# A change to a kernel

A Trainium2 kernel in Tile. Each change is traced through the code before it is run; then its result is given, and at the end why.

## The inputs

From the reference program:

~~~python
D_MODEL = 2048
BATCH = 1
SEQ = 512
DEPTH = 1
DEC_BATCH = 8
DEC_SEQ = 16
PAST_LEN = 512
CHUNK = 64
QBLOCK = 128
HEAD_DIM = 128
SB_HEADS = 6
BAND_HEADS = 6
MEM_HEADS = 4
SB_WIDTH = SB_HEADS * HEAD_DIM
BAND_WIDTH = BAND_HEADS * HEAD_DIM
MEM_WIDTH = MEM_HEADS * HEAD_DIM
N_MEM = 256
BAND_LEFT_CHUNKS = 8
BAND_ROWS = BAND_LEFT_CHUNKS * CHUNK
MAX_REL = 256
IN_WIDTH = 4 * SB_WIDTH + 4 * BAND_WIDTH + 2 * MEM_WIDTH + 3 * D_MODEL
RMS_EPS = 1e-6
NEG_INF = -1e30
kernel_name = "sandwich_gated_stickbreak_chunkband_stream_step"
_drawn_inputs = setup_inputs
def setup_inputs(seed: int = 0) -> dict:
    key = jax.random.key(seed)
    ks = jax.random.split(key, 24)
    nrm = lambda k, shape, scale: jax.random.normal(k, shape, jnp.float32) * scale
    band_rows = min(BAND_ROWS, PAST_LEN)
    return {
        'x_prompt': nrm(ks[0], (BATCH, SEQ, D_MODEL), 1.0),
        'x_sample': nrm(ks[1], (DEC_BATCH, DEC_SEQ, D_MODEL), 1.0),
        'cache_sb_k': nrm(ks[2], (DEPTH, DEC_BATCH, PAST_LEN, SB_HEADS, HEAD_DIM), 1.0),
        'cache_sb_v': nrm(ks[3], (DEPTH, DEC_BATCH, PAST_LEN, SB_HEADS, HEAD_DIM), 1.0),
        'cache_band_k': nrm(ks[4], (DEPTH, DEC_BATCH, band_rows, BAND_HEADS, HEAD_DIM), 1.0),
        'cache_band_v': nrm(ks[5], (DEPTH, DEC_BATCH, band_rows, BAND_HEADS, HEAD_DIM), 1.0),
        'cache_mem_k': nrm(ks[6], (DEPTH, DEC_BATCH, N_MEM, MEM_HEADS, HEAD_DIM), 1.0),
        'cache_mem_v': nrm(ks[7], (DEPTH, DEC_BATCH, N_MEM, MEM_HEADS, HEAD_DIM), 1.0),
        'mem_prompt': nrm(ks[8], (BATCH, N_MEM, D_MODEL), 1.0),
        'g_pre': 1.0 + nrm(ks[9], (DEPTH, D_MODEL), 0.02),
        'w_in': nrm(ks[10], (DEPTH, D_MODEL, IN_WIDTH), D_MODEL ** -0.5),
        'rel_bias': nrm(ks[11], (DEPTH, BAND_HEADS, 2 * MAX_REL + 1), 0.1),
        'g_mem': 1.0 + nrm(ks[12], (DEPTH, D_MODEL), 0.02),
        'w_mem_kv': nrm(ks[13], (DEPTH, D_MODEL, 2 * MEM_WIDTH), D_MODEL ** -0.5),
        'w_up_sb': nrm(ks[14], (DEPTH, SB_WIDTH, D_MODEL), SB_WIDTH ** -0.5),
        'w_up_band': nrm(ks[15], (DEPTH, BAND_WIDTH, D_MODEL), BAND_WIDTH ** -0.5),
        'w_up_mem': nrm(ks[16], (DEPTH, MEM_WIDTH, D_MODEL), MEM_WIDTH ** -0.5),
        'w_out': nrm(ks[17], (DEPTH, D_MODEL, D_MODEL), D_MODEL ** -0.5),
        'g_post': 1.0 + nrm(ks[18], (DEPTH, D_MODEL), 0.02),
    }
def setup_inputs(seed=0):
    import zlib
    import numpy as np
    out = dict(_drawn_inputs(seed))
    spreads = {}
    factors = {'rel_bias': 4.855, 'g_mem': 2.902, 'g_post': 4.021}
    for name, (base, spread) in spreads.items():
        noise = np.random.default_rng([zlib.crc32(name.encode()), seed]).standard_normal(out[name].shape)
        drawn = base * np.exp(spread * noise) if base else spread * noise
        out[name] = __import__('jax').numpy.asarray(drawn.astype(out[name].dtype))
    for name, factor in factors.items():
        out[name] = (out[name] * factor).astype(out[name].dtype)
    return out
~~~

## The kernel

This version passes the check below. Parts that the changes do not touch are left out, as marked.

~~~python
from contextlib import ExitStack
import concourse.bass as bass
import concourse.tile as tile
from concourse import mybir
from concourse.masks import make_identity
from concourse._compat import with_exitstack
F32 = mybir.dt.float32
F32R = mybir.dt.float32r
AF = mybir.ActivationFunctionType
ALU = mybir.AluOpType
AX = mybir.AxisListType
PSUM = bass.MemoryType.PSUM
DRAM = bass.MemoryType.DRAM
P = 128
D = 2048
KB = D // P
KH = KB // 2
TP = 512
NB = 8
TS = 16
NT = TP + NB * TS
HF = NT // 2
PAST = 512
NMEM = 256
REL = 256
EXT = 656
EPS = 1e-6
NEG = -1e30
SCALE = 128.0 ** -0.5
B = dict(wr=3, wh=4, wl=4, kc=2, kt=4, vc=8, b=2, e=2, raw=1, q=1, k=1, v=1, wt=1)
BESIDE = 24
PACE = 8
FIRST = 4
ORDER = (0, 6, 1, 12, 2, 7, 3, 13, 4, 8, 5, 14, 9, 15, 10, 11)
C_SB, C_BD, C_MM, C_GATE = 0, 3072, 6144, 7168
# ... lines 36 to 43 left out
):
    nc = tc.nc
    PE, ACT, DVE, POOL, SP = nc.tensor, nc.scalar, nc.vector, nc.gpsimd, nc.sync
    KQ = SP
    x_p = x_prompt[0]
    x_s = x_sample.rearrange("b t d -> (b t) d")
    w_in, w_kv, w_o = w_in[0], w_mem_kv[0], w_out[0]
    pw = ctx.enter_context(tc.tile_pool(name="pw", bufs=2))
    const = ctx.enter_context(tc.tile_pool(name="const", bufs=1))
    xs = ExitStack()
    xpool = xs.enter_context(tc.tile_pool(name="xpool", bufs=1, side="right", reuse_waits="tile"))
    dpool = ctx.enter_context(tc.tile_pool(name="dpool", bufs=1, space=DRAM))
    ident = const.tile([P, P], F32, name="ident")
    make_identity(nc, ident)
    msb = const.tile([P, P], F32, name="msb")
    nsb = const.tile([P, P], F32, name="nsb")
    mbd = const.tile([P, P], F32, name="mbd")
    xq = [[None, None], [None, None]]
    for i, j in ((0, 0), (0, 1), (1, 0), (1, 1)):
        xq[i][j] = tuple(xpool.tile([P, KH, HF], F32R, name=f"x{n}{i}{j}") for n in "hl")
    rext_d = dpool.tile([6, EXT], F32, name="rext_d")
    kv_d = dpool.tile([NMEM, 1024], F32, name="kv_d")
    st_d = [dpool.tile([P, TS + 512], F32, name=f"st_d{h}") for h in range(6)]
    keys_d = [dpool.tile([P, NB, (NMEM if i >= 12 else PAST)], F32, name=f"keys_d{i}") for i in range(16)]
    osg_d = [dpool.tile([P, NT], F32, name=f"osg_d{i}") for i in range(16)]
    b12_d = dpool.tile([P, KH, HF], F32, name="b12_d")
    raw_d = [[dpool.tile([P, NT], F32, name=f"raw_d{n}_{h}") if n in (0, 3) or n == 1 and h < 12 else None for h in range(16)]
             for n in range(4)]
    nat_d = [[dpool.tile([NT, P], F32, name=f"nat_d{n}_{h}") for h in range(12)] for n in range(2)]
    sig_d = [dpool.tile([P, NT], F32, name=f"sig_d{i}") for i in range(3 * KB)]
    def ext_ap(h, off, dims):
        t = rext_d[h:h + 1, off:off + 1]
        return bass.AP(tensor=t.tensor, offset=t.offset, ap=dims)
    def rows_of(prompt, sample, t):
        return prompt[t * P:(t + 1) * P] if t < 4 else sample
    def by_stream(ap):
        return ap.rearrange("p (a j i) -> p j a i", a=2, i=TS)
    def by_group(ap):
        return ap.rearrange("p (j a i) -> p j a i", a=2, i=TS)
    def split(hi, lo, src):
        ACT.copy(hi, src)
        DVE.tensor_tensor(lo, src, hi.bitcast(F32), op=ALU.subtract)
    class Slab:
        def __init__(self, tiles, step):
            self.tiles, self.step = tiles, step
        def __getitem__(self, at):
            return self.tiles[at[1] // self.step][:, at[1] % self.step]
    def parts_of(srcs, pool=None, bufs=None):
        hs, ls = [], []
        for src in srcs:
            shape = list(src.shape)
            wh = (pool or pw).tile(shape, F32R, tag="wh", name="wh", bufs=bufs or B["wh"])
            wl = (pool or pw).tile(shape, F32R, tag="wl", name="wl", bufs=bufs or B["wl"])
            split(wh, wl, src)
            hs.append(wh)
            ls.append(wl)
        step = srcs[0].shape[1]
        return Slab(hs, step), Slab(ls, step)
    def load_w(src, shape, pool=None, bufs=None):
        raw = pw.tile(shape, F32, tag="wr", name="wr", bufs=B["wr"])
        SP.dma_start(raw, src)
        step = 512 // shape[2]
        return parts_of([raw[:, k:min(k + step, shape[1])] for k in range(0, shape[1], step)], pool, bufs)
    def rms_scale(ss, pool, tag):
        t = pool.tile([P, 4], F32, tag=tag, name=tag)
        v, s, r, q = (t[:, i:i + 1] for i in range(4))
        DVE.tensor_scalar(v, ss, 1.0 / D, EPS, op0=ALU.mult, op1=ALU.add)
        ACT.activation(s, v, AF.Sqrt)
        DVE.reciprocal(r, s)
        DVE.tensor_tensor(q, r, r, op=ALU.mult)
        DVE.tensor_tensor(q, q, v, op=ALU.mult)
        DVE.tensor_scalar(q, q, -0.5, 1.5, op0=ALU.mult, op1=ALU.add)
        DVE.tensor_tensor(r, r, q, op=ALU.mult)
        return r
    def last_on(engine):
        return next(i for i in reversed(nc.cur_bb.bb.instructions) if i.engine == engine.engine)
    last_mm, back = None, False
    psx = ExitStack()
    ps_acc = psx.enter_context(tc.tile_pool(name="ps_acc", bufs=2, space=PSUM))
    ps_a = psx.enter_context(tc.tile_pool(name="ps_a", bufs=4, space=PSUM))
    def bank(name, own=False):
        return ps_a.tile([P, 512], F32, tag="ps" if own else "pa", name=name, bufs=1 if own else 3)
    def mm3(out, ah, al, bh, bl, start, stop):
        PE.matmul(out, ah, bh, start=start, stop=False)
        PE.matmul(out, ah, bl, start=False, stop=False)
        PE.matmul(out, al, bh, start=False, stop=stop)
# ... lines 130 to 143 left out
    def proj(*args):
        for _ in proj_steps(*args):
            pass
    def x_proj_steps(col, acc):
        nonlocal last_mm, back
        steps, back = proj_steps(w_in, col, KB, x_src, acc, 8, back), False
        for _ in range(KB // 4):
            with tc.issue_after(last_mm or last_on(PE)):
                next(steps)
            last_mm = last_on(PE)
            yield
    def x_src(k):
        h, l = ([xq[k // KH][j][n][:, k % KH] for j in range(2)] for n in range(2))
        return h, l
    def new_acc():
        return ps_acc.tile([P, 2, 512], F32, tag="acc", name="acc")
    def halves(t):
        return t.rearrange("p (s n) -> p s n", s=2)
    with ExitStack() as m0:
        pm = m0.enter_context(tc.tile_pool(name="pm", bufs=1))
        rb = pm.tile([6, 2 * REL + 1], F32, name="rb")
        rext = pm.tile([6, EXT], F32, name="rext")
        def sumsq(xr):
            junk = pm.tile([P, D], F32, tag="junk", name="junk")
            ss = pm.tile([P, 1], F32, tag="ss", name="ss", bufs=2)
            ACT.activation(junk, xr, AF.Square, accum_out=ss)
            return ss
        def raw_rows():
            return pm.tile([P, D], F32, tag="xr", name="xr", bufs=4)
        gm = pm.tile([KB, P], F32, name="gm")
        SP.dma_start(gm, g_mem.rearrange("l (k p) -> (l k) p", p=P))
        grow = pm.tile([1, D], F32, name="grow")
        SP.dma_start(grow, g_pre[0:1, :])
        ones = pm.tile([1, P], F32, name="ones")
        POOL.memset(ones, 1.0)
        mem = [raw_rows() for _ in range(2)]
        def load_mem(q):
            for t in range(2):
                SP.dma_start(mem[t][:, q * 512:(q + 1) * 512], mem_prompt[0, t * P:(t + 1) * P, q * 512:(q + 1) * 512])
# ... lines 183 to 185 left out
        gT = pm.tile([P, KB], F32, name="gT")
        DVE.tensor_copy(gT, tp[:, :KB])
        mh = pm.tile([P, KB, NMEM], F32R, name="mh")
        ml = pm.tile([P, KB, NMEM], F32R, name="ml")
        def mem_blocks(k0):
            tp = bank("tp", k0 % 8 == 6).rearrange("p (k n) -> p k n", k=2)
            for kk in range(2):
                k = k0 + kk
                for t in range(2):
                    PE.transpose(tp[:, kk, t * P:(t + 1) * P], mem[t][:, k * P:(k + 1) * P], ident)
                g = gT[:, k:k + 1]
                ACT.activation(mh[:, k], tp[:, kk], AF.Copy, scale=g)
                DVE.scalar_tensor_tensor(ml[:, k], tp[:, kk], g, mh[:, k].bitcast(F32),
                                         op0=ALU.mult, op1=ALU.subtract)
        mtmp = pm.tile([P, P], F32, tag="junk", name="mtmp")
        POOL.memset(mtmp, 1.0)
        POOL.affine_select(mtmp, mtmp, pattern=[[-TS, NB], [-1, TS]], compare_op=ALU.is_gt,
                           fill=0.0, base=0, channel_multiplier=1)
        POOL.affine_select(mtmp, mtmp, pattern=[[TS, NB], [0, TS]], compare_op=ALU.is_ge,
                           fill=0.0, base=TS - 1, channel_multiplier=-1)
# ... lines 206 to 208 left out
        ntmp = pm.tile([P, P], F32, tag="junk", name="ntmp")
# ... lines 210 to 215 left out
        gbx = pm.tile([P, D], F32, name="gbx")
        mr = []
        def mem_rms():
            for t in range(2):
                mr.append(rms_scale(sumsq(mem[t]), pm, f"rsm{t}"))
        xrs = []
        def load_x(t):
            xrs.append(raw_rows())
            SP.dma_start(xrs[t], rows_of(x_p, x_s, t))
# ... lines 225 to 239 left out
        def load_bias():
            SP.dma_start(rb, rel_bias[0])
            DVE.tensor_copy(rext[:, 0:384], rb[:, 129:513])
            DVE.tensor_copy(rext[:, 384:EXT], rb[:, 512:513].to_broadcast([6, EXT - 384]))
            POOL.dma_start(rext_d, rext)
            for h in range(6):
                POOL.dma_start(st_d[h].rearrange("(b t) n -> b t n", t=TS),
                               ext_ap(h, 112, [[0, NB], [1, TS], [1, TS + 512]]))
        extra = {}
        def spread_g():
            for n in range(4):
                t = bank("gb", n == 3)
                PE.matmul(t, ones, grow[:, n * 512:(n + 1) * 512], start=True, stop=True)
                ACT.copy(gbx[:, n * 512:(n + 1) * 512], t)
        for at, f in (*((0, lambda q=q: load_mem(q)) for q in range(1, 4)), (2, spread_g),
                      *((at, lambda t=t: load_x(t)) for t, at in enumerate((4, 5, 7, 8, 9))), (6, mem_rms),
                      *((at, lambda t=t: norm_x(t)) for t, at in enumerate((5, 6, 8, 9, 10))), (15, load_bias)):
            extra.setdefault(at, []).append(f)
        for cb in range(2):
# ... lines 259 to 271 left out
            kv = pm.tile([P, 2, 512], F32, tag="kv", name="kv")
# ... lines 273 to 276 left out
    stg = ctx.enter_context(tc.tile_pool(name="stg", bufs=3))
    def zero_padded(nkb):
        qm = pa.tile([P, 4, 64], F32, name=f"qm{nkb}")
        wTm = pa.tile([P, nkb, 4, 64], F32, name="wTm")
        for t in (qm, wTm):
            POOL.memset(t, 0.0)
        return qm, wTm
    def masked(t, lead):
        ap = t[:, 0, 0, 0:TS] if lead else t[:, 0, 0:TS]
        part = list(ap.ap[0])
        n = (lead or 1) * 4
        return bass.AP(tensor=ap.tensor, offset=ap.offset, ap=[part, [64, n], [48, 2], [1, TS]])
    def ins_of(x):
        return x.ins if hasattr(x, "ins") else x
    def interleave(*gens):
        gens = list(gens)
        while gens:
            for g in list(gens):
                try:
                    next(g)
                except StopIteration:
                    gens.remove(g)
    def loaded(n, h):
        t = pa.tile([P, NT], F32, tag=f"l{n}", name=f"l{n}")
        SP.dma_start(t, raw_d[n][h])
        return t
    def head_g(h):
        sg = pa.tile([P, NT], F32, tag="sg", name="sg", bufs=2)
        SP.dma_start(sg, raw_d[3][h])
        return sg
    def split_q(t, need_new=True):
        qh = pa.tile([P, TP], F32R, tag="qh", name="qh")
        ql = pa.tile([P, TP], F32R, tag="ql", name="ql")
        split(qh, ql, t[:, :TP])
        qr = None
        if need_new:
            qr = pa.tile([P, P], F32, tag="qr", name="qr")
            ACT.copy(by_group(qr), by_stream(t[:, TP:]))
        DVE.tensor_copy(masked(qm, 0), by_stream(t[:, TP:]))
        return qh, ql, qr
    def split_v(nat):
        vh = pa.tile([P, 4, P], F32R, tag="vh", name="vh")
        vl = pa.tile([P, 4, P], F32R, tag="vl", name="vl")
        n = nat.shape[1]
        split(vh[:, :n], vl[:, :n], nat)
        return vh, vl
    def w_tiles():
        return (pa.tile([P, 1024], F32R, tag="wth", name="wth", bufs=B["wt"]), pa.tile([P, 1024], F32R, tag="wtl", name="wtl", bufs=B["wt"]))
    def causal_prompt(q, k, v, sg, kind, strip):
        qh, ql, kh, kl, vh, vl = *q, *k, *v
        def weights(qb):
# ... lines 328 to 332 left out
            b = pa.tile([P, NT], F32, tag="b", name="b", bufs=B["b"])
            if kind == "sb":
                e = pa.tile([P, NT], F32, tag="e", name="e", bufs=B["e"])
# ... lines 336 to 346 left out
        def tiles(pair):
            w = [t.rearrange("p (k n) -> p k n", n=256) for t in w_tiles()]
            for t in w:
                POOL.memset(t[:, 2 * pair + 1, 0:P].bitcast(F32), 0.0)
            return w
        def turn(w, qb, b):
            tp = bank("tp")
            for kb in range(qb + 1):
                PE.transpose(tp[:, kb * P:(kb + 1) * P], b[:, kb * P:(kb + 1) * P], ident)
            c = slice(qb % 2 * P, (qb % 2 + 1) * P)
            split(w[0][:, :qb + 1, c], w[1][:, :qb + 1, c], tp[:, :(qb + 1) * P].rearrange("p (k n) -> p k n", n=P))
        def values(w, pair):
            o = bank("o")
            nkb = 2 * pair + 2
            for kb in range(nkb):
                mm3(o[:, :256], vh[:, kb], vl[:, kb], w[0][:, kb], w[1][:, kb], kb == 0, kb == nkb - 1)
            c = slice(pair * 256, pair * 256 + 256)
            DVE.tensor_tensor(sg[:, c], o[:, :256], sg[:, c], op=ALU.mult)
# ... lines 365 to 382 left out
    def stick(b, e, n):
        DVE.tensor_tensor_scan(e[:, 0:n][:, ::-1], e[:, 0:n][:, ::-1], e[:, 0:n][:, ::-1], 1.0,
                               op0=ALU.mult, op1=ALU.bypass)
        DVE.tensor_tensor(b[:, 0:n - 1], b[:, 0:n - 1], e[:, 1:n], op=ALU.mult)
    def softmax(p, s, scale=1.0):
        t = pa.tile([P, 3], F32, tag="sm", name="sm", bufs=4)
        DVE.tensor_reduce(t[:, 0:1], s, op=ALU.max, axis=AX.X, negate=True)
        if scale != 1.0:
            DVE.tensor_scalar(t[:, 0:1], t[:, 0:1], scale, None, op0=ALU.mult)
        ACT.activation(p, s, AF.Exp, bias=t[:, 0:1], scale=scale, accum_out=t[:, 1:2])
        DVE.reciprocal(t[:, 2:3], t[:, 1:2])
        DVE.tensor_scalar(p, p, t[:, 2:3], None, op0=ALU.mult)
    def mem_prompt_att(q, k, v, sg):
        qh, ql, kh, kl, vh, vl = *q, *k, *v
        wth, wtl = (t.rearrange("p (k n) -> p k n", n=512) for t in w_tiles())
        def turn(qb, b):
            tp = bank("tp")
            for kb in range(2):
                PE.transpose(tp[:, kb * P:(kb + 1) * P], b[:, kb * P:(kb + 1) * P], ident)
            c = slice(qb * P, (qb + 1) * P)
            split(wth[:, :, c], wtl[:, :, c], tp[:, :NMEM].rearrange("p (k n) -> p k n", n=P))
        for qb in range(4):
# ... lines 405 to 409 left out
            b = pa.tile([P, NT], F32, tag="b", name="b", bufs=B["b"])[:, :NMEM]
# ... lines 411 to 418 left out
    def sample_score(ck, qr, kr, kind, strips, left):
        nc_ = ck.shape[2]
        new = kind != "mm"
        def load_k(b):
            t = pa.tile([P, 32, 32], F32, tag="kc", name="kc", bufs=B["kc"])[:, :2 * nc_ // 32]
            t = t.rearrange("p c i -> p (c i)")
            SP.dma_start(t.rearrange("p (b n) -> p b n", b=2), ck[:, b:b + 2])
            return t
        s = bank("s", True)
        for par in range(2):
            kts = []
            for j in range(0, 4, 2):
                kc = load_k(4 * par + j)
                for h in range(2):
                    kt = pa.tile([P, TP], F32, tag="kt", name="kt", bufs=B["kt"])[:, :nc_]
# ... lines 434 to 436 left out
            def score(j):
                return PE.matmul(s[32 * j:32 * j + 32, :nc_], qm[:, j, par * 32:par * 32 + 32], kts[j],
                                 start=par == 0, stop=par == 1, tile_position=(0, 32 * j))
# ... lines 440 to 443 left out
        at = "b" if kind == "sb" else "e"
        b = pa.tile([P, NT], F32, tag=at, name=at, bufs=B[at])[:, :NT if new else nc_]
# ... lines 446 to 448 left out
        if kind == "sb":
            e = pa.tile([P, NT], F32, tag="e", name="e", bufs=B["e"])
# ... lines 451 to 463 left out
    def sample_out(cv, vn, sg, left, head):
# ... lines 465 to 468 left out
        for b_ in range(NB):
            t = pa.tile([P, 4, P], F32, tag="vc", name="vc", bufs=B["vc"])[:, :nkb]
# ... lines 471 to 477 left out
        if new:
            t2 = bank("t2")
            PE.transpose(t2[:, :P], b[:, TP:], ident)
            wn = pa.tile([P, P], F32, tag="wn", name="wn")
# ... lines 482 to 495 left out
        on = pa.tile([P, P], F32, tag="on", name="on")
# ... lines 497 to 503 left out
    def tokens(t):
        return t.rearrange("l b t h e -> (l b t) h e")
    def causal_head(i):
        kind, h = ("sb", i) if i < 6 else ("bd", i - 6)
        cv = (cache_sb_v, cache_band_v)[i // 6]
        kp, vp, ks, vs = (tokens(t)[:, h] for t in ((sbk_p, sbv_p, sbk_s, sbv_s), (bdk_p, bdv_p, bdk_s, bdv_s))[i // 6])
        strip, strips = None, None
        if kind == "bd":
            strip = pa.tile([P, 512], F32, tag="strip", name="strip")
            SP.dma_start(strip, ext_ap(h, 0, [[1, P], [1, 512]]))
            st = pa.tile([P, TS + 512], F32, tag="st1", name="st1")
            SP.dma_start(st, st_d[h])
            st2 = pa.tile([P, P], F32, tag="st2", name="st2")
# ... lines 517 to 522 left out
        nat = pa.tile([P, 4, P], F32, tag="nat", name="nat")
        SP.dma_start(nat, nat_d[1][i][:TP].rearrange("(t p) e -> p t e", p=P))
        POOL.dma_start(vp.rearrange("(t p) e -> p t e", p=P), nat)
        vn = pa.tile([P, P], F32, tag="vn", name="vn", bufs=2)
# ... lines 527 to 531 left out
        kh = pa.tile([P, TP], F32R, tag="kh", name="kh")
        kl = pa.tile([P, TP], F32R, tag="kl", name="kl")
# ... lines 534 to 536 left out
        kn = pa.tile([P, P], F32, tag="knT", name="knT")
# ... lines 538 to 542 left out
    def mem_head(h):
        vn = pa.tile([P, 4, P], F32, tag="nat", name="vnm")[:, :2]
        kn = pa.tile([P, NT], F32, tag="l2", name="knm")[:, :NMEM].rearrange("p (t e) -> p t e", t=2)
# ... lines 546 to 552 left out
        qh, ql, _ = split_q(qt, False)
        kh = pa.tile([P, TP], F32R, tag="kh", name="kh")[:, :NMEM]
        kl = pa.tile([P, TP], F32R, tag="kl", name="kl")[:, :NMEM]
# ... lines 556 to 562 left out
    tpool = gs.enter_context(tc.tile_pool(name="tpool", bufs=1, reuse_waits="tile"))
    def operand(n, pool):
        return tuple(pool.tile([P, KH, HF], F32R, name=f"t{c}{n}") for c in "hl")
    def put_sig(i, sig, queue=ACT):
        queue.dma_start(sig_d[i], sig)
    def gate_steps(i, queue=ACT):
        acc = new_acc()
        yield from x_proj_steps(C_GATE + i * P, acc)
        sig = stg.tile([P, NT], F32, tag="sig", name="sig")
        ACT.activation(halves(sig), acc[:, :, :HF], AF.Sigmoid)
        put_sig(i, sig, queue)
    t2, t1 = operand(2, tpool), operand(1, tpool)
    tpool2 = gs.enter_context(tc.tile_pool(name="tpool2", bufs=1, reuse_waits="tile"))
    t3, t4 = b12, operand(4, tpool2)
    sw = gs.enter_context(tc.tile_pool(name="sw", bufs=1, reuse_waits="tile"))
    def staged(slab):
        if slab:
            return sw.tile([P, 2, HF], F32, tag="wr2", name="r3", bufs=B["wr"])
        return sw.tile([P, 2, HF], F32, tag="rx", name="rx")
    def sums(k):
        r2, r1, r4 = (sw.tile([P, 2, HF], F32, tag="ws", name="rs", bufs=3) for _ in range(3))
        r3 = staged(k < 6)
        ks = slice(k, k + 2)
        for eng, t, q in ((POOL, r4, b21), (DVE, r1, b11), (DVE, r3, b12), (DVE, r2, b22)):
            eng.tensor_tensor(t, q[0][:, ks].bitcast(F32), q[1][:, ks].bitcast(F32), op=ALU.add)
        POOL.dma_start(b12_d[:, ks], r3)
        for t, x, y in ((r1, r3, r1), (r3, r2, r3), (r2, r2, r1), (r4, r4, r2)):
            DVE.tensor_tensor(t, x, y, op=ALU.subtract)
        for t, r in ((t1, r1), (t2, r2), (t4, r4)):
            split(t[0][:, ks], t[1][:, ks], r)
        return lambda: split(t3[0][:, ks], t3[1][:, ks], r3)
    third = []
    for i in range(FIRST):
        for _ in gate_steps(i):
            pass
        third.append(sums(2 * i))
    def load_quads(col, places=(0, 1, 0, 1)):
        raws = []
        for h in range(2):
            for c in range(2):
                pool, n = ((pw, "wr"), (sw, "wr2"))[places[2 * h + c]]
                t = pool.tile([P, 4, 2 * P], F32, tag=n, name=n, bufs=B["wr"])
                r = (h * KH + c * 4) * P
                SP.dma_start(t, w_in[r:r + 4 * P, col:col + 2 * P].rearrange("(k p) c -> p k c", p=P))
                raws.append(t)
        return [[[raws[2 * h + c][:, :, b * P:(b + 1) * P] for c in range(2)] for h in range(2)] for b in range(2)]
    def pieces(t):
        return [t[:, 4 * c:4 * c + 4] for c in range(2)]
    def block_pair(col, put, first=False, last=False):
        (a11, a12), (a21, a22) = load_quads(col, (0, 0, 0, 1) if first else (0, 1, 0, 1))
        def comb(eng, a, b, op):
            t = sw.tile([P, KH, P], F32, tag="ws", name="ws", bufs=3)
            for c, o in enumerate(pieces(t)):
                eng.tensor_tensor(o, a[c], b[c], op=op)
            return pieces(t)
        def product(bank_, w, x, first):
            wh, wl = parts_of(w)
            for k in range(KH):
                for n, (a, b) in enumerate(((wh, x[0]), (wh, x[1]), (wl, x[0]))):
                    PE.matmul(bank_, a[:, k], b[:, k], start=first and k == 0 and n == 0, stop=k == KH - 1 and n == 2,
                              skip_group_check=not first)
        def half(own=False):
            return bank("q", own)[:, :HF]
        o0, o1 = (stg.tile([P, NT], F32, tag="sig", name="sig") for _ in range(2))
        lo, hi = slice(0, HF), slice(HF, NT)
        def add(t, q):
            DVE.tensor_tensor(t, t, q, op=ALU.add)
# ... lines 630 to 666 left out
    def put_gate(i):
        def put(n, t, q):
            if q is None:
                ACT.activation(t, t, AF.Sigmoid)
            else:
                ACT.activation(t[:, HF:], t[:, HF:], AF.Sigmoid)
                ACT.activation(t[:, :HF], q, AF.Sigmoid)
            put_sig(i + n, t)
        return put
    def put_raw(n, h):
        def put(b, t, q):
            if q is not None:
                ACT.copy(t[:, :HF], q)
            if n == 3:
                u = sw.tile([P, NT], F32, tag="sl", name="sl")
# ... lines 682 to 684 left out
            if n in (1, 2):
                u = sw.tile([P, NT], F32, tag="sl", name="nl")
# ... lines 687 to 693 left out
    def cut_keys(i, b0, n):
        src, h = ((cache_sb_k, i), (cache_band_k, i - 6), (cache_mem_k, i - 12))[min(i // 6, 2)]
        for a in range(4):
            SP.dma_start(keys_d[i][32 * a:32 * a + 32, b0:b0 + n].rearrange("j b (c i) -> j (b c) i", i=32),
                         src[0, b0:b0 + n, :, h, 32 * a:32 * a + 32].rearrange("b (c j) i -> j (b c) i", j=32))
    gates = [*range(KB), *range(2 * KB, 3 * KB), *range(KB, 2 * KB)]
    pairs = [(c + 768 * n + h * P, put_raw(n, i + h)) for c, i in ((C_BD, 6), (C_SB, 0)) for n in range(4) for h in range(0, 6, 2)]
    pairs += [(C_MM + 512 * n + h * P, put_raw(3 * n, 12 + h)) for n in range(2) for h in range(0, 4, 2)]
    pairs += [(C_GATE + i * P, put_gate(i)) for i in gates[FIRST:-BESIDE:2]]
    cuts = [(i, b, 2) for i in ORDER for b in range(0, NB, 2)]
    for n, (col, put) in enumerate(pairs):
        block_pair(col, put, n == 0, n == len(pairs) - 1)
        with tc.issue_after(last_on(SP)):
            for _ in range(2):
                if n and cuts:
# ... lines 709 to 711 left out
    br = ExitStack()
    branches = ((w_up_sb, 6, 0, 0), (w_up_mem, 4, 12, 2 * KB), (w_up_band, 6, 6, KB))
    def fill_steps(done):
        for i in gates[-BESIDE:]:
            yield from gate_steps(i, POOL)
        xs.close()
        pm = ctx.enter_context(tc.tile_pool(name="mraw", bufs=1, side="right", reuse_waits="tile"))
        merged = pm.tile([P, KB, NT], F32, name="merged")
        po = br.enter_context(tc.tile_pool(name="osgp", bufs=6, side="right", reuse_waits="tile"))
        def load_o(i):
            r = po.tile([P, NT], F32, tag="sig", name="or", bufs=4)
            SP.dma_start(r, osg_d[i])
            hh = po.tile([P, NT], F32R, tag="oh", name="oh")
            ll = po.tile([P, NT], F32R, tag="ol", name="ol")
            split(hh, ll, r)
            return hh, ll
        for n, (w_up, nh, i0, g0) in enumerate(branches):
            while not done.issuperset(range(i0, i0 + nh)):
                yield
            parts = [load_o(i0 + h) for h in range(nh)]
            def o_src(k):
                return [[t[:, j * HF:(j + 1) * HF] for j in range(2)] for t in parts[k]]
            for j in (k + i for k in range(KH) for i in (0, KH)):
                yield from up_steps(w_up, nh, o_src, j, n, merged[:, j], g0, po)
        up_done.append(merged)
    def up_steps(w_up, nh, src, j, n, m, g0, po):
        nonlocal last_mm
        acc = new_acc()
        steps = proj_steps(w_up[0], j * P, nh, src, acc)
        for _ in range((nh + 3) // 4):
            with tc.issue_after(last_mm):
                next(steps)
            last_mm = last_on(PE)
            yield
        sig = po.tile([P, NT], F32, tag="sig", name="sig", bufs=4)
        SP.dma_start(sig, sig_d[g0 + j])
        if n == 0:
            DVE.tensor_tensor(halves(m), acc[:, :, :HF], halves(sig), op=ALU.mult)
        else:
            DVE.tensor_tensor(halves(sig), acc[:, :, :HF], halves(sig), op=ALU.mult)
            POOL.tensor_tensor(m, m, sig, op=ALU.add)
    up_done = []
    with tc.tile_pool(name="att", bufs=1, reuse_waits="tile") as pa:
# ... lines 755 to 757 left out
        def fill(n=1):
            for _ in range(n):
                next(filler, None)
        for n, h in enumerate(ORDER):
            with tc.issue_after(last_mm or last_on(PE)):
                prompt, score, out = causal_head(h) if h < 12 else mem_head(h - 12)
            fill()
            parts_, due = [rest, prompt, score], 0
            while parts_:
                for g in list(parts_):
                    with tc.issue_after(last_mm or last_on(PE)):
                        if next(g, parts_) is parts_:
                            parts_.remove(g)
# ... lines 771 to 776 left out
        for _ in rest:
            pass
        done.add(ORDER[-1])
        for _ in filler:
            pass
    merged = up_done[0]
    (a11, a21), (a12, a22) = ([merged[:, k * KH:(k + 1) * KH, t * 256:(t + 1) * 256] for t in range(2)] for k in range(2))
# ... lines 784 to 786 left out
    pg = ctx.enter_context(tc.tile_pool(name="pg", bufs=1, reuse_waits="tile"))
    t1s = ctx.enter_context(tc.tile_pool(name="pt1", bufs=1, reuse_waits="tile"))
    t0s = ExitStack()
    t0p = t0s.enter_context(tc.tile_pool(name="pt0", bufs=1, reuse_waits="tile"))
    py = ctx.enter_context(tc.tile_pool(name="py", bufs=1, side="right", reuse_waits="tile"))
    ps_y = ctx.enter_context(tc.tile_pool(name="ps_y", bufs=1, space=PSUM, reuse_waits="tile"))
    C = 512
    behind = last_on(SP)
    sh, sl = (pg.tile([P, KB, P], F32R, name=f"s{n}") for n in "hl")
    tw = [p.tile([P, KH, C], F32, name="tw") for p in (t0p, t1s)]
    def rows(raw):
        h, l = (pg.tile([P, KH, 256], F32R, tag=f"g{n}", name=f"g{n}", bufs=2) for n in "hl")
        for k in range(0, KH, 2):
            split(h[:, k:k + 2], l[:, k:k + 2], raw[:, k:k + 2])
        return h, l
    def rowsum(out, a, b, op, eng=DVE):
        for k in range(0, KH, 2):
            ks = slice(k, k + 2)
            eng.tensor_tensor(out[:, ks], a[:, ks], b[:, ks], op=op)
    g1h, g1l = (pg.tile([P, KH, 256], F32R, tag=f"g{n}", name=f"g{n}", bufs=2) for n in "hl")
    g5h, g5l = (pg.tile([P, KH, 256], F32R, tag=f"g{n}", name=f"g{n}", bufs=2) for n in "hl")
    for k in range(KH):
        split(g1h[:, k], g1l[:, k], a11[:, k])
        DVE.tensor_tensor(a21[:, k], a21[:, k], a22[:, k], op=ALU.add)
        split(g5h[:, k], g5l[:, k], a21[:, k])
        for i in (k, KH + k):
            split(sh[:, i], sl[:, i], ms[:, i])
    gpb = py.tile([P, D], F32, name="gpb")
    SP.dma_start(gpb, g_post[0:1, :].to_broadcast([P, D]))
    yt = [py.tile([P, D], F32, name=f"yt{t}") for t in range(5)]
    ssq = py.tile([P, 5, 4], F32, name="ssq")
    part = py.tile([P, 5], F32, name="part")
    def w_at(half, g, right, k):
        c = (2 * g + right) * C
        r = (half * KH + k) * P
        return w_o[r:r + 2 * P, c:c + C].rearrange("(k p) c -> p k c", p=P)
    def slab(half, g, right, k):
        t = pw.tile([P, 2, C], F32, tag="wr", name="wr", bufs=B["wr"])
        SP.dma_start(t, w_at(half, g, right, k))
        return t
    def cut(t, *where):
        return parts_of([t[:, n:n + 1] for n in range(2)], *where)
    def at(g, right):
        return slice((2 * g + right) * C, (2 * g + right + 1) * C)
    def times(acc, gh, gl, c, k0, parts, first, last):
        wh, wl = parts
        for n in range(2):
            k = k0 + n
            mm3(acc, gh[:, k, c], gl[:, k, c], wh[:, n], wl[:, n], first and k % KH == 0, last and k % KH == KH - 1)
    tok = [slice(i * P, (i + 1) * P) for i in range(2)]
    everything = slice(0, P)
    def square(t, cs, src):
        sq = stg.tile([P, NT], F32, tag="sig", name="sq")
        n = cs.start // C
        ACT.activation(sq[:, :C], src, AF.Square, scale=D ** -0.5, accum_out=ssq[:, t, n:n + 1])
    def scale(t, cs, src):
        DVE.scalar_tensor_tensor(yt[t][:, cs], src, -0.5, gpb[:, cs], op0=ALU.mult, op1=ALU.mult)
    owed = []
    def done_at(t, cs):
        owed.append((t, cs))
    def settle(n=20):
        for t, cs in owed[:n]:
            square(t, cs, yt[t][:, cs])
            scale(t, cs, yt[t][:, cs])
        del owed[:n]
    def add(t, cs, src, other=None):
        DVE.tensor_tensor(yt[t][:, cs], src, yt[t][:, cs] if other is None else other, op=ALU.add)
    ya = [[ps_y.tile([P, C], F32, name=f"ya{g}{i}") for i in range(2)] for g in range(2)]
    def pair_banks():
        return [ps_y.tile([P, C], F32, tag="cc", name="cc", bufs=2) for _ in range(2)]
    def one_bank():
        return ps_y.tile([P, C], F32, tag="cs", name="cs", bufs=2)
    for g in range(2):
        cs1, cs2 = at(g, 0), at(g, 1)
        s = one_bank()
        for k in range(0, KH, 2):
            r = slab(0, g, 0, k)
            with tc.issue_after(behind):
                SP.dma_start(tw[g][:, k:k + 2], w_at(0, g, 1, k))
            p = cut(r)
            DVE.tensor_tensor(tw[g][:, k:k + 2], tw[g][:, k:k + 2], r, op=ALU.subtract)
            for i in range(2):
                times(ya[g][i], g1h, g1l, tok[i], k, p, True, True)
            times(s, sh, sl, everything, k, p, True, True)
        for i in range(2):
            ACT.copy(yt[i][:, cs1], ya[g][i])
        for c in (cs1, cs2):
            ACT.copy(yt[4][:, c], s)
    rowsum(a21, a21, a11, ALU.subtract)
    g6 = rows(a21)
    for g in range(2):
        cs1, cs2 = at(g, 0), at(g, 1)
        s, cc = one_bank(), pair_banks()
        for k in range(0, KH, 2):
            p = cut(tw[g][:, k:k + 2])
            r = slab(1, g, 1, k)
            DVE.tensor_tensor(tw[g][:, k:k + 2], r, tw[g][:, k:k + 2], op=ALU.subtract)
            times(s, sh, sl, everything, k, p, True, True)
            for i in range(2):
                times(cc[i], g5h, g5l, tok[i], k, p, True, True)
        for i in range(2):
            ACT.copy(yt[2 + i][:, cs2], cc[i])
        add(4, cs2, s)
    def into(g, gh, gl, k, p, which=(0, 1)):
        wh, wl = p
        for i in which:
            for n in range(2):
                a, b = gh[:, k + n, tok[i]], gl[:, k + n, tok[i]]
                for l, r in ((a, wh), (a, wl), (b, wh)):
                    PE.matmul(ya[g][i], l, r[:, n], start=False, stop=k + n == KH - 1 and r is wh and l is b,
                              skip_group_check=True)
    for g in range(2):
        for k in range(0, KH, 2):
            into(g, *g6, k, cut(tw[g][:, k:k + 2]))
        for i in range(2):
            add(i, at(g, 1), ya[g][i], yt[2 + i][:, at(g, 1)])
    g2 = rows(a12)
    rowsum(a11, a22, a21, ALU.subtract)
    rowsum(a21, a12, a21, ALU.subtract)
    g3 = rows(a21)
    for g in range(2):
        s, cc = one_bank(), pair_banks()
        for k in range(0, KH, 2):
            r = slab(1, g, 0, k)
            p = cut(r)
            DVE.tensor_tensor(tw[g][:, k:k + 2], r, tw[g][:, k:k + 2], op=ALU.subtract)
            times(s, sh, sl, everything, KH + k, p, True, True)
            for i in range(2):
                times(cc[i], *g2, tok[i], k, p, True, True)
        for i in range(2):
            add(i, at(g, 0), cc[i])
        add(4, at(g, 0), s)
        for i in (0, 1, 4):
            done_at(i, at(g, 0))
    g7 = rows(a11)
    for g in range(2):
        s, cc = one_bank(), pair_banks()
        def third(k):
            r = slab(1, g, 1, k)
            q = slab(0, g, 1, k)
            p = cut(r)
            DVE.tensor_tensor(q, r, q, op=ALU.subtract)
            times(s, sh, sl, everything, KH + k, p, True, True)
            for i in range(2):
                times(cc[i], *g3, tok[i], k, p, True, True)
            return q
        q = third(0)
        for k in range(0, KH, 2):
            p = cut(q)
            if k + 2 < KH:
                q = third(k + 2)
            into(g, *g7, k, p)
        settle()
        for i in range(2):
            add(i, at(g, 1), cc[i])
        add(4, at(g, 1), s)
        for i in range(2):
            add(2 + i, at(g, 1), ya[g][i])
        for i in (0, 1, 4, 2, 3):
            done_at(i, at(g, 1))
    def finish(t):
        n = py.tile([P, 4], F32, tag="n", name="n", bufs=2)
        v, s_, r, q = (n[:, i:i + 1] for i in range(4))
        DVE.tensor_tensor(v, ssq[:, t, 2:3], part[:, t:t + 1], op=ALU.add)
        ACT.activation(s_, v, AF.Sqrt)
        DVE.reciprocal(r, s_)
        DVE.scalar_tensor_tensor(q, r, r, v, op0=ALU.mult, op1=ALU.mult)
        DVE.scalar_tensor_tensor(q, q, -3.0, r, op0=ALU.add, op1=ALU.mult)
        if t == 4:
            for c in (slice(n * C, (n + 1) * C) for n in range(4)):
                ACT.activation(yt[t][:, c], yt[t][:, c], AF.Copy, scale=q)
            POOL.dma_start(yt[t], rows_of(x_p, x_s, t), accum_op=ALU.add)
            POOL.dma_start(rows_of(y_p[0], y_s.rearrange("b t d -> (b t) d"), t), yt[t])
            return
        for c in (slice(n * C, (n + 1) * C) for n in range(4)):
            DVE.scalar_tensor_tensor(yt[t][:, c], yt[t][:, c], q, xres[:, t, c], op0=ALU.mult, op1=ALU.add)
            SP.dma_start(y_p[0, t * P:(t + 1) * P, c], yt[t][:, c])
    def sum_but(t):
        DVE.tensor_tensor(part[:, t:t + 1], ssq[:, t, 0:1], ssq[:, t, 1:2], op=ALU.add)
        DVE.scalar_tensor_tensor(part[:, t:t + 1], part[:, t:t + 1], EPS, ssq[:, t, 3:4], op0=ALU.add, op1=ALU.add)
    g4 = rows(a22)
    xres = merged.rearrange("p k n -> p (k n)").rearrange("p (t d) -> p t d", t=5)
    for t in range(4):
        SP.dma_start(xres[:, t], x_p[t * P:(t + 1) * P])
    for k in range(0, KH, 2):
        into(0, *g4, k, cut(tw[0][:, k:k + 2]))
        settle(2)
    for i in range(2):
        square(2 + i, at(0, 0), ya[0][i])
        scale(2 + i, at(0, 0), ya[0][i])
    settle()
    for t in (0, 1, 4, 2, 3):
        sum_but(t)
    t0s.close()
    pl = ctx.enter_context(tc.tile_pool(name="pl", bufs=1, reuse_waits="tile"))
    slabs = [(k, cut(tw[1][:, k:k + 2], *((pl, 4) if k >= 4 else ()))) for k in range(0, KH, 2)]
    for t in (4, 0, 1):
        finish(t)
    for i in range(2):
        for k, p in slabs:
            into(1, *g4, k, p, (i,))
        scale(2 + i, at(1, 0), ya[1][i])
        square(2 + i, at(1, 0), ya[1][i])
        finish(2 + i)
_INS = ['x_prompt', 'x_sample', 'cache_sb_k', 'cache_sb_v', 'cache_band_k', 'cache_band_v',
        'cache_mem_k', 'cache_mem_v', 'mem_prompt', 'g_pre', 'w_in', 'rel_bias', 'g_mem',
        'w_mem_kv', 'w_up_sb', 'w_up_band', 'w_up_mem', 'w_out', 'g_post']
_OUTS = [(1, 512, 2048), (8, 16, 2048)] + [(1, 1, 512, 6, 128)] * 4 + [(1, 1, 256, 4, 128)] * 2 \
    + [(1, 8, 16, 6, 128)] * 4
def kernel(**inputs):
# ... lines 997 to 1001 left out
    for name in _INS:
        a = np.ascontiguousarray(inputs[name])
        arrays[f"in_{name}_dram"] = a
        args.append(nc.dram_tensor(f"in_{name}_dram", a.shape, mybir.dt.from_np(a.dtype), kind="ExternalInput").ap())
    for i, shape in enumerate(_OUTS):
        args.append(nc.dram_tensor(f"out_{i}_dram", shape, F32, kind="ExternalOutput").ap())
# ... lines 1008 to 1012 left out
~~~

## The check

Each version is built for the chip and then run in the instruction-level simulator with its race detector on. The run must end, and the outputs must be finite and agree with the reference within bounds. A version can fail by a data race, a semaphore race, a deadlock, NaN or inf, wrong values, a read of memory that it has not written, or a refusal by the build. The simulator fills memory that was never written with NaN and refuses most reads of bytes that still belong to an earlier tile. Tile gives a tile its slot at its first write; tiles of one tag take their slots in the order in which the code first writes them, while other ready work may be reordered; a deadlock over slots is found when the kernel is built. The race detector takes semaphore waits and drains, with what follows from them, as order. Queue order serves between TensorE's matmuls and transposes, except in the row-tile case below; on another engine it does not order a compute instruction's write after an earlier compute instruction's read, whatever the distance. It also counts as data races, when nothing orders them, two engines on one PSUM bank and 32-partition quadrant, reads included; two matmuls from different row tiles of one tiling mode into one bank and quadrant; and two Pool instructions in which different Q7 cores both read or both write the same 16 partitions, the cores being counted from each operand's start partition. A wait on an engine's compute instruction covers its earlier compute instructions. Most reads of SBUF or PSUM bytes last written under another tensor's name are refused, padding included.

## Change 1, to the kernel above

~~~diff
--- before.py
+++ after.py
@@ -719,7 +719,7 @@
         merged = pm.tile([P, KB, NT], F32, name="merged")
         po = br.enter_context(tc.tile_pool(name="osgp", bufs=6, side="right", reuse_waits="tile"))
         def load_o(i):
-            r = po.tile([P, NT], F32, tag="sig", name="or", bufs=4)
+            r = po.tile([P, NT], F32, tag="or", name="or", bufs=4)
             SP.dma_start(r, osg_d[i])
             hh = po.tile([P, NT], F32R, tag="oh", name="oh")
             ll = po.tile([P, NT], F32R, tag="ol", name="ol")
@@ -743,7 +743,7 @@
                 next(steps)
             last_mm = last_on(PE)
             yield
-        sig = po.tile([P, NT], F32, tag="sig", name="sig", bufs=4)
+        sig = stg.tile([P, NT], F32, tag="sig", name="sig")
         SP.dma_start(sig, sig_d[g0 + j])
         if n == 0:
             DVE.tensor_tensor(halves(m), acc[:, :, :HF], halves(sig), op=ALU.mult)
@@ -808,7 +808,8 @@
     for k in range(KH):
         split(g1h[:, k], g1l[:, k], a11[:, k])
         DVE.tensor_tensor(a21[:, k], a21[:, k], a22[:, k], op=ALU.add)
-        split(g5h[:, k], g5l[:, k], a21[:, k])
+        ACT.activation(g5h[:, k], a21[:, k], AF.Copy, scale=-1.0)
+        DVE.scalar_tensor_tensor(g5l[:, k], a21[:, k], -1.0, g5h[:, k].bitcast(F32), op0=ALU.mult, op1=ALU.subtract)
         for i in (k, KH + k):
             split(sh[:, i], sl[:, i], ms[:, i])
     gpb = py.tile([P, D], F32, name="gpb")
@@ -826,6 +827,11 @@
         return t
     def cut(t, *where):
         return parts_of([t[:, n:n + 1] for n in range(2)], *where)
+    def cut_q(q):
+        wh, wl = ([pw.tile([P, 1, C], F32R, tag=n, name=n, bufs=B[n]) for _ in range(2)] for n in ("wh", "wl"))
+        for n in range(2):
+            split(*(w[n].rearrange("p k (h c) -> p (k h) c", c=q.shape[3]) for w in (wh, wl)), q[:, n])
+        return Slab(wh, 1), Slab(wl, 1)
     def at(g, right):
         return slice((2 * g + right) * C, (2 * g + right + 1) * C)
     def times(acc, gh, gl, c, k0, parts, first, last):
@@ -845,9 +851,10 @@
     def done_at(t, cs):
         owed.append((t, cs))
     def settle(n=20):
-        for t, cs in owed[:n]:
-            square(t, cs, yt[t][:, cs])
-            scale(t, cs, yt[t][:, cs])
+        with tc.issue_after(last_on(ACT)), tc.issue_after(last_on(DVE)):
+            for t, cs in owed[:n]:
+                square(t, cs, yt[t][:, cs])
+                scale(t, cs, yt[t][:, cs])
         del owed[:n]
     def add(t, cs, src, other=None):
         DVE.tensor_tensor(yt[t][:, cs], src, yt[t][:, cs] if other is None else other, op=ALU.add)
@@ -864,7 +871,7 @@
             with tc.issue_after(behind):
                 SP.dma_start(tw[g][:, k:k + 2], w_at(0, g, 1, k))
             p = cut(r)
-            DVE.tensor_tensor(tw[g][:, k:k + 2], tw[g][:, k:k + 2], r, op=ALU.subtract)
+            DVE.tensor_tensor(tw[g][:, k:k + 2], r, tw[g][:, k:k + 2], op=ALU.subtract)
             for i in range(2):
                 times(ya[g][i], g1h, g1l, tok[i], k, p, True, True)
             times(s, sh, sl, everything, k, p, True, True)
@@ -879,14 +886,13 @@
         s, cc = one_bank(), pair_banks()
         for k in range(0, KH, 2):
             p = cut(tw[g][:, k:k + 2])
-            r = slab(1, g, 1, k)
-            DVE.tensor_tensor(tw[g][:, k:k + 2], r, tw[g][:, k:k + 2], op=ALU.subtract)
+            POOL.dma_start(tw[g][:, k:k + 2], w_at(1, g, 1, k), accum_op=ALU.add)
             times(s, sh, sl, everything, k, p, True, True)
             for i in range(2):
                 times(cc[i], g5h, g5l, tok[i], k, p, True, True)
         for i in range(2):
             ACT.copy(yt[2 + i][:, cs2], cc[i])
-        add(4, cs2, s)
+        DVE.tensor_tensor(yt[4][:, cs2], yt[4][:, cs2], s, op=ALU.subtract)
     def into(g, gh, gl, k, p, which=(0, 1)):
         wh, wl = p
         for i in which:
@@ -900,50 +906,79 @@
             into(g, *g6, k, cut(tw[g][:, k:k + 2]))
         for i in range(2):
             add(i, at(g, 1), ya[g][i], yt[2 + i][:, at(g, 1)])
+    def quarters(ks, cols):
+        n = 1024 // (cols.stop - cols.start)
+        t = merged[:, ks, cols]
+        return [t[:, i:i + n].rearrange("p (k h) c -> p k h c", k=2) for i in range(0, ks.stop - ks.start, n)]
+    def fetch(g, n, q):
+        for i in range(2):
+            SP.dma_start(q[:, i], w_at(0, g, 1, 2 * n)[:, i].rearrange("p (h c) -> p h c", c=q.shape[3]))
+    def less(t, g, right, k):
+        with tc.issue_after(last_on(ACT)):
+            ACT.activation(t, t, AF.Copy, scale=-1.0)
+        w = w_at(1, g, right, k)
+        if len(t.shape) == 3:
+            POOL.dma_start(t, w, accum_op=ALU.add)
+        else:
+            for i in range(2):
+                POOL.dma_start(t[:, i], w[:, i].rearrange("p (h c) -> p h c", c=t.shape[3]), accum_op=ALU.add)
+    first, second = slice(0, KH), slice(KH, KB)
+    lower, upper = slice(0, 256), slice(256, TP)
     g2 = rows(a12)
     rowsum(a11, a22, a21, ALU.subtract)
     rowsum(a21, a12, a21, ALU.subtract)
     g3 = rows(a21)
+    q12 = [quarters(second, lower) + quarters(first, upper), quarters(slice(0, KB), slice(TP, NT)) + quarters(first, lower)]
+    for n in range(4):
+        fetch(0, n, q12[0][n])
+    for n in range(2):
+        fetch(1, n, q12[1][n])
     for g in range(2):
         s, cc = one_bank(), pair_banks()
         for k in range(0, KH, 2):
             r = slab(1, g, 0, k)
             p = cut(r)
-            DVE.tensor_tensor(tw[g][:, k:k + 2], r, tw[g][:, k:k + 2], op=ALU.subtract)
             times(s, sh, sl, everything, KH + k, p, True, True)
             for i in range(2):
                 times(cc[i], *g2, tok[i], k, p, True, True)
+            if g:
+                less(q12[0][k // 2], 0, 1, k)
+            else:
+                less(tw[0][:, k:k + 2], 0, 0, k)
         for i in range(2):
             add(i, at(g, 0), cc[i])
         add(4, at(g, 0), s)
         for i in (0, 1, 4):
             done_at(i, at(g, 0))
     g7 = rows(a11)
+    for n in range(2, 4):
+        fetch(1, n, q12[1][n])
     for g in range(2):
         s, cc = one_bank(), pair_banks()
-        def third(k):
-            r = slab(1, g, 1, k)
-            q = slab(0, g, 1, k)
-            p = cut(r)
-            DVE.tensor_tensor(q, r, q, op=ALU.subtract)
+        for k in range(0, KH, 2):
+            p = cut(slab(1, g, 1, k))
             times(s, sh, sl, everything, KH + k, p, True, True)
             for i in range(2):
                 times(cc[i], *g3, tok[i], k, p, True, True)
-            return q
-        q = third(0)
-        for k in range(0, KH, 2):
-            p = cut(q)
-            if k + 2 < KH:
-                q = third(k + 2)
-            into(g, *g7, k, p)
-        settle()
+            if g:
+                less(tw[1][:, k:k + 2], 1, 0, k)
+            else:
+                less(q12[1][k // 2], 1, 1, k)
+            settle(k // 2)
         for i in range(2):
             add(i, at(g, 1), cc[i])
         add(4, at(g, 1), s)
+        for i in (0, 1, 4):
+            done_at(i, at(g, 1))
+    g4 = rows(a22)
+    for g in range(2):
+        for k in range(0, KH, 2):
+            into(g, *g7, k, cut_q(q12[g][k // 2]))
+            if not g:
+                settle(k // 2)
         for i in range(2):
             add(2 + i, at(g, 1), ya[g][i])
-        for i in (0, 1, 4, 2, 3):
-            done_at(i, at(g, 1))
+            done_at(2 + i, at(g, 1))
     def finish(t):
         n = py.tile([P, 4], F32, tag="n", name="n", bufs=2)
         v, s_, r, q = (n[:, i:i + 1] for i in range(4))
@@ -952,36 +987,36 @@
         DVE.reciprocal(r, s_)
         DVE.scalar_tensor_tensor(q, r, r, v, op0=ALU.mult, op1=ALU.mult)
         DVE.scalar_tensor_tensor(q, q, -3.0, r, op0=ALU.add, op1=ALU.mult)
-        if t == 4:
-            for c in (slice(n * C, (n + 1) * C) for n in range(4)):
+        cols = [slice(n * C, (n + 1) * C) for n in range(4)]
+        if t in (0, 1, 4):
+            for c in cols:
                 ACT.activation(yt[t][:, c], yt[t][:, c], AF.Copy, scale=q)
             POOL.dma_start(yt[t], rows_of(x_p, x_s, t), accum_op=ALU.add)
             POOL.dma_start(rows_of(y_p[0], y_s.rearrange("b t d -> (b t) d"), t), yt[t])
             return
-        for c in (slice(n * C, (n + 1) * C) for n in range(4)):
-            DVE.scalar_tensor_tensor(yt[t][:, c], yt[t][:, c], q, xres[:, t, c], op0=ALU.mult, op1=ALU.add)
+        for c in cols:
+            DVE.scalar_tensor_tensor(yt[t][:, c], yt[t][:, c], q, xres[:, t - 2, c], op0=ALU.mult, op1=ALU.add)
             SP.dma_start(y_p[0, t * P:(t + 1) * P, c], yt[t][:, c])
     def sum_but(t):
         DVE.tensor_tensor(part[:, t:t + 1], ssq[:, t, 0:1], ssq[:, t, 1:2], op=ALU.add)
         DVE.scalar_tensor_tensor(part[:, t:t + 1], part[:, t:t + 1], EPS, ssq[:, t, 3:4], op0=ALU.add, op1=ALU.add)
-    g4 = rows(a22)
-    xres = merged.rearrange("p k n -> p (k n)").rearrange("p (t d) -> p t d", t=5)
-    for t in range(4):
-        SP.dma_start(xres[:, t], x_p[t * P:(t + 1) * P])
+    settle()
+    for t in (4, 0, 1, 2, 3):
+        sum_but(t)
+    for t in (4, 0, 1):
+        with tc.issue_after(last_on(ACT)), tc.issue_after(last_on(DVE)):
+            finish(t)
+    xres = merged.rearrange("p k n -> p (k n)")[:, :2 * D].rearrange("p (t d) -> p t d", t=2)
+    for i in range(2):
+        SP.dma_start(xres[:, i], x_p[(2 + i) * P:(3 + i) * P])
     for k in range(0, KH, 2):
         into(0, *g4, k, cut(tw[0][:, k:k + 2]))
-        settle(2)
     for i in range(2):
         square(2 + i, at(0, 0), ya[0][i])
         scale(2 + i, at(0, 0), ya[0][i])
-    settle()
-    for t in (0, 1, 4, 2, 3):
-        sum_but(t)
     t0s.close()
     pl = ctx.enter_context(tc.tile_pool(name="pl", bufs=1, reuse_waits="tile"))
-    slabs = [(k, cut(tw[1][:, k:k + 2], *((pl, 4) if k >= 4 else ()))) for k in range(0, KH, 2)]
-    for t in (4, 0, 1):
-        finish(t)
+    slabs = [(k, cut(tw[1][:, k:k + 2], *((pl, 4) if k < 4 else ()))) for k in range(0, KH, 2)]
     for i in range(2):
         for k, p in slabs:
             into(1, *g4, k, p, (i,))
~~~

### Trace

1. The diff in order.
   - `load_o`: `r` moves from tag "sig" to tag "or" in `osgp`, bufs 4.
   - `up_steps`: `sig` moves from `po` to `stg`, tag "sig", 3 slots.
   - g5h/g5l become the split of minus a21.
   - New `cut_q`, using tags "wh" and "wl".
   - `settle` gains two `issue_after` edges.
   - First g loop: the sign of `tw` flips.
   - Second loop: slab plus subtract becomes an accumulating POOL DMA into `tw[g]`, and `yt[4]` subtracts `s`.
   - New `quarters`, `fetch`, `less`, `q12`, which are views of `merged`.
   - The g2/g3/g7/g4 loops are reordered.
   - `finish` sends t = 0, 1, 4 by accumulating DMA; `xres` shrinks to two rows.
   - `sum_but`, the full `settle()` and the first `finish` calls move ahead of the g4 products on `ya[0]`.
   - `pl` takes k < 4 instead of k >= 4.

2. Space in `osgp`. Before: sig 4, oh 6, ol 6, each 2560 B. After: or 4, oh 6, ol 6. The growth is zero, and `stg` keeps its three slots of [P, NT]. For `stg` "sig", each use in `up_steps` is allocate, `SP.dma_start(sig, sig_d[g0 + j])`, then one DVE read (and a POOL add when n > 0), after which the slot is free. No user holds a slot while awaiting a later one in these lines, so no slot cycle appears.

3. Signs through `tw`. The first loop gives `tw = r - tw`, i.e. W(0,g,0) - W(0,g,1). The second loop multiplies that by g5, which is now minus (a21 + a22): `ACT.activation(g5h..., scale=-1.0)` and the residual `-a21 - g5h`. Two sign changes cancel in `cc`. For `s` only one operand changed sign, and `DVE.tensor_tensor(yt[4][:, cs2], yt[4][:, cs2], s, op=ALU.subtract)` undoes it. Then the accumulate gives tw = W(1,g,1) + W(0,g,0) - W(0,g,1), equal to the old `r - tw`. Consistent.

4. Is the accumulating DMA legal and ordered? It is issued from POOL, and the Trainium skill's DMA page allows per-element accumulation only on the GpSimd path and warns that nothing holds the destination bytes meanwhile. Its earlier readers are the splits inside `cut(tw[g][:, k:k + 2])`, and the next readers are `into(g, *g6, ...)`'s cuts. All name the same tile, so Tile's access history orders both sides. In `less`, `ACT.activation(t, t, AF.Copy, scale=-1.0)` writes t before the accumulate, again through the tile. Closed by that shared tile.

5. `quarters` by hand. For `lower`, n = 1024 // 256 = 4; `second` has 8 k's, so i = 0, 4 gives two pieces [P, 2, 2, 256]. `first, upper` gives two more: `q12[0]` has four. For `slice(TP, NT)`, n = 1024 // 128 = 8; KB = 16 gives two pieces [P, 2, 4, 128], plus two of `first, lower`: four. `fetch` splits a 512-column row as (h c) with c = 256 or 128; the shapes match.

6. Is `merged` free when fetched over? From the tuple assignment, a11 is first/lower, a21 first/upper, a12 second/lower, a22 second/upper. `q12[0]` covers a12 and a21, fetched after `g2 = rows(a12)`, the last `rowsum` and `g3 = rows(a21)`. `q12[1][0:2]` covers the sample columns, where `ms` probably lives (its definition is left out); the `split(sh...)` of `ms` is far earlier. `q12[1][2:4]` covers a11, fetched after `g7 = rows(a11)`. a22 is untouched until `g4 = rows(a22)`. No needed operand is overwritten.

7. First, middle and last trips of `less`. In the g2 loop, g = 0 turns `tw[0]` into W(1,0,0) - tw[0], and g = 1 turns `q12[0]` into W(1,0,1) - W(0,0,1). In the g3 loop, g = 0 does `q12[1]` and g = 1 does `tw[1]`. The g7 loop then reads `q12[g][k // 2]` for k = 0, 2, 4, 6, i.e. indices 0 to 3. The old `third` computed W(1,g,1) - W(0,g,1), the same value.

8. `cut_q` and slots. Each call writes two wh and two wl; bufs are 3 and 4, as in `cut`, which also makes two of each. The views "p k (h c) -> p (k h) c" of [P, 1, 512] become [P, h, c], matching `q[:, n]`. For the tags gh/gl with bufs 2 the order is g1, g5, g6, g2, g3, g7, g4; g4 takes g3's slot after the g3 products. No wait points forward.

9. `settle` and its counts. `settle(k // 2)` passes 0, 1, 2, 3; with 0 it handles nothing. Entries for t = 0, 1, 4 reach `owed` only after their last `add`; entries (2 + i, at(g,1)) are added after `add(2 + i, at(g, 1), ya[g][i])`. The full `settle()` after the g7 loop empties the list.

10. Which columns of `ssq` exist by then? `square` writes `ssq[:, t, n:n + 1]` with n = cs.start // C = 2g + right. For t = 0, 1, 4: at(0,0), at(1,0), at(0,1), at(1,1) are all owed, so n = 0, 2, 1, 3 are written. For t = 2, 3 only at(0,1) and at(1,1) are owed, so n = 1 and 3.

11. Who reads what in the moved block? `for t in (4, 0, 1, 2, 3): sum_but(t)` runs `DVE.tensor_tensor(part[:, t:t + 1], ssq[:, t, 0:1], ssq[:, t, 1:2], op=ALU.add)`. For t = 2 that reads `ssq[:, 2, 0:1]`. The only writer of that column is `square(2 + i, at(0, 0), ya[0][i])`, which now stands after `into(0, *g4, ...)`, below the `sum_but` loop. In the old code `sum_but` came after those squares; the diff removes that second placement.

12. Could anything else fill those bytes, or could scheduling rescue them? `ssq = py.tile([P, 5, 4], F32, name="ssq")` has no memset. `scale` writes `yt`, not `ssq`. Dependencies follow code order, so the later square is a write after this read and cannot be placed ahead of it. The same holds for `ssq[:, 3, 0:1]`. The read is therefore of bytes not yet written under `ssq`: NaN fill if never used, or data that an earlier tile of that region left. Either way `part[2]` would be made of them.

13. The rest of the tail. `finish(2 + i)` adds column 2, squared just before it. `xres[:, t - 2, c]` indexes 0 and 1 and holds 2 * D = 4096 floats of `merged`, loaded after the `cut_q` reads of those bytes. `finish` for 0, 1, 4 follows complete `sum_but` inputs. `pl` still holds two slabs, i.e. four wh and four wl with bufs 4. These add no earlier failure.

14. Weighing. The buffer reuse, signs, shapes and slots traced come out sound. The moved `sum_but(2)` and `sum_but(3)` read column 0 of `ssq` before its only writer, on every schedule. The forecast is a failure by an unwritten (or foreign) read, met before the resulting NaN could reach outputs of rows 2 and 3.

Verdict before the run: it reads memory that it has not written, or goes out of bounds (chance of passing: 3 in 100).

### Result

The version read memory that it had not written, or went out of bounds.

~~~text
RuntimeError: Attempt to read data for sbuf tensor ssq_20801 (id: 3018) accessed memory that's potentially conflicting with
  - ol_19864 (line 725, id: 2901)
~~~

## Trying a fix

Step 11 found this fault, and step 12 its form: the refused `ssq_20801` read is the early `sum_but` of t = 2 or 3 on column 0, whose bytes last belonged to `ol_19864`, the `ll` tile of line 725. Those two sums must follow `square(2 + i, at(0, 0), ya[0][i])`.

~~~diff
--- before.py
+++ after.py
@@ -1002,5 +1002,5 @@
         DVE.scalar_tensor_tensor(part[:, t:t + 1], part[:, t:t + 1], EPS, ssq[:, t, 3:4], op0=ALU.add, op1=ALU.add)
     settle()
-    for t in (4, 0, 1, 2, 3):
+    for t in (4, 0, 1):
         sum_but(t)
     for t in (4, 0, 1):
@@ -1015,4 +1015,5 @@
         square(2 + i, at(0, 0), ya[0][i])
         scale(2 + i, at(0, 0), ya[0][i])
+        sum_but(2 + i)
     t0s.close()
     pl = ctx.enter_context(tc.tile_pool(name="pl", bufs=1, reuse_waits="tile"))
~~~

Columns 0, 1 and 3 of `ssq` are now written before each `sum_but`, and column 2 before each `finish`. The early sums for t = 4, 0 and 1 stay where the change put them. No tile, slot or byte is added. The remaining risk is a second fault behind the refused read, such as a race of the accumulating DMAs or of the `xres` loads; the shared tiles order both, so a pass is likely. Chance of passing: 88 in 100.

The patched version passed the check.

The pass confirms that with both hunks in, no read of unwritten or foreign bytes of `ssq` is left and no second fault shows in the simulator; the patched version was not run on a chip. The patch cures the fault. It gives up only the early place of the sums for t = 2 and 3; the early sums for 4, 0 and 1 stay. No run tested either hunk alone.

## Why change 1 failed

The deciding rule, that most reads of SBUF or PSUM bytes last written under another tensor's name are refused, comes from the check. Before change 1 the `sum_but` loop stood after every square that writes a column it reads (0, 1 and 3), and code order protected it; the squares of column 2 for t = 2 and 3 came later, and `finish` reads that column.

By the code a chip would be harmed too: `part` for rows 2 and 3 would hold leftover data, and `finish` would scale those outputs by it (not run).

The trace in hindsight. Steps 10 to 12 decided it, and they hold. Step 12 left open NaN fill or an earlier tile's data; the message settles an earlier tile's data. Step 8 miscounts: `wh=4, wl=4` gives both tags four slots, not 3 and 4, which leaves more room and changes nothing in the verdict. Step 6 guessed that `ms` lies in the sample columns, its definition being left out. The patched version keeps the accumulating DMAs, `quarters`, `cut_q` and the sign changes, and passes, which agrees with the conclusions of steps 3 to 9 in the simulator only.

To carry over. When a reduction over several columns is moved earlier, list for each row index which columns have been written by the new place; here rows 2 and 3 got column 0 later than rows 0, 1 and 4.
